# A change to a kernel

A Trainium2 kernel in raw Bass. Each change is traced through the code before it is run; then its result is given, and at the end why.

## The inputs

From the reference program:

~~~python
D_MODEL = 1024
BATCH = 1
SEQ = 512
DEPTH = 2
GRID_W = 64
CTX_LEN = 256
N_MOD = 9
D_FF = 2816
MACARON = 0.5
A_HEADS = 8
QK_NOPE = 64
QK_ROPE = 32
V_DIM = 64
Q_RANK = 384
KV_RANK = 256
A_WIDTH = A_HEADS * V_DIM
ATTN_SCALE = 1.0 / math.sqrt(QK_NOPE + QK_ROPE)
ROPE_BASE = 10000.0
Q_BLOCK = 128
CHUNK = 128
B_GROUPS = 4
B_GROUP_CH = 128
B_WIDTH = B_GROUPS * B_GROUP_CH
OFF_KV = Q_RANK
OFF_KR = Q_RANK + KV_RANK
OFF_B = OFF_KR + QK_ROPE
IN_E = OFF_B + 2 * B_WIDTH
CONV_W = 31
LN_EPS = 1e-5
RMS_EPS = 1e-6
ALPHA = (2 * DEPTH) ** 0.25
BETA = (8 * DEPTH) ** -0.25
N_EVEN = (DEPTH + 1) // 2
N_ODD = DEPTH // 2
_first_inputs = first_inputs
_narrow_inputs = first_inputs
DEPTH_2 = 1
GLA_HEADS = 4
GLA_DK = 128
GLA_DV = 128
GLA_RANK = 16
GLA_TAU = 16.0
GLA_CHUNK = 16
DIL_PATTERNS = ((128, 1), (512, 4), (2048, 16))
DIL_GROUPS = 3
DIL_HEADS = 4
DIL_DH = 128
DIL_BLOCK = 128
N_GROUPS = 4
EXPERTS_PER_GROUP = 8
N_EXPERTS = N_GROUPS * EXPERTS_PER_GROUP
TOP_K = 2
def setup_inputs(seed=0):
    out = dict(first_inputs(seed))
    for name, value in second_inputs(seed + 1).items():
        if name != "x":
            out[name + "_2"] = value
    return out
def setup_inputs(seed=0):
    import zlib
    import numpy as np
    out = dict(_drawn_inputs(seed))
    spreads = {}
    factors = {'gla_out_norm_g_2': 3.579,
     'dil_q_norm_g_2': 8.0,
     'dil_k_norm_g_2': 8.0,
     'b_branch_gate_2': 8.0,
     'b_router_group_2': 6.793,
     'b_router_expert_2': 6.36,
     'norm2_g_2': 2.827}
    for name, (base, spread) in spreads.items():
        noise = np.random.default_rng([zlib.crc32(name.encode()), seed]).standard_normal(out[name].shape)
        drawn = base * np.exp(spread * noise) if base else spread * noise
        out[name] = jnp.asarray(drawn.astype(out[name].dtype))
    for name, factor in factors.items():
        out[name] = (out[name] * factor).astype(out[name].dtype)
    return out
~~~

## The kernel

This version passes the check below. Parts that the changes do not touch are left out, as marked.

~~~python
import math
from contextlib import ExitStack
import concourse.bass as bass
from concourse import mybir
P = 128
ACT = mybir.ActivationFunctionType
ALU = mybir.AluOpType
AXX = mybir.AxisListType.X
F32 = mybir.dt.float32
F32R = mybir.dt.float32r
U32 = mybir.dt.uint32
I32 = mybir.dt.int32
D = 1024
KD = D // P
S = 512
# ... lines 16 to 25 left out
HEADS = 8
# ... lines 27 to 38 left out
EXPERTS = 32
# ... lines 40 to 42 left out
SLOTS = 4
# ... lines 44 to 86 left out
class WeightRing:
# ... lines 88 to 90 left out
        self.used = {}
    def plan(self, bodies, tail, source, per=SLOTS):
        self.sections.append((self.total, per, bodies, tail, source))
        self.total += per * bodies + tail
    def _load(self, sp, n, i, r):
        base, per, _, _, source = self.sections[n]
# ... lines 97 to 100 left out
        elif base + per * i + r >= SLOTS:
            before = base + per * i + r - SLOTS
# ... lines 103 to 110 left out
        for n, (base, per, bodies, tail, _) in enumerate(self.sections):
# ... lines 112 to 129 left out
    def ahead(self, sp, *used):
# ... lines 131 to 133 left out
        base, per, bodies, tail, _ = self.sections[self.entered - 1]
# ... lines 135 to 170 left out
def plan_weights(k):
# ... lines 172 to 227 left out
    def merge(view, i, r):
# ... lines 229 to 247 left out
def load_and_modulate(k, chosen, gate_rows):
    nc, a, W = k.nc, k.a, k.weights
    NT = T0 // P
    with ExitStack() as st:
# ... lines 252 to 275 left out
        def _(sp):
            for name in FIRST:
                sp.dma_start(vec[COLUMN[name]:COLUMN[name] + KD, 0, :], k.flat[name]).then_inc(s_first, 16)
            sp.dma_start(k.ident[:], a["k_ident"]).then_inc(s_con, 16)
# ... lines 280 to 283 left out
        def _(pool):
            pool.memset(k.ones[:], 1.0).then_inc(s_clear, 1)
# ... lines 286 to 301 left out
        def _(pe):
# ... lines 303 to 324 left out
            pe.transpose(half(6)[:, 512 - 2 * KD:512], vec[0:2 * KD, 0, :], k.ident[0:2 * KD, 0:2 * KD]).then_inc(s_vt, 1)
# ... lines 326 to 378 left out
        def _(dve):
# ... lines 380 to 410 left out
            dve.wait_ge(s_vc, 2)
# ... lines 412 to 417 stand in the diff
        for at, width in halves:
# ... lines 419 to 421 left out
def ffn_stage(k, name, l, s, idx, segments, extra=None, norm=None, gate=None):
    nc, W = k.nc, k.weights
    T = sum(n for _, _, n in segments)
# ... lines 425 to 428 left out
    with ExitStack() as st:
# ... lines 430 to 447 left out
        G, U, Y = k.PS[0:2], k.PS[2:4], k.PS[0:2]
        CREDIT = 2
        @block.sync
        def _(sp):
            def used(first, n):
# ... lines 453 to 466 left out
        def _(pe):
# ... lines 468 to 513 left out
            def columns(i, n, steps):
                before = sum(extras_of(n, extra)[:steps[0]])
                for q in range(before, before + sum(extras_of(n, extra)[c] for c in steps)):
                    pe.wait_ge(s_acc, i * (A * KD * conds) + (q + 1) * KD * conds)
                    for half in range(2):
                        j = i * (2 * A) + (2 * (extra.first + q) + half)
                        for w in range(conds):
                            out = cols[:, j:j + 1, w] if isinstance(j, int) else cols[:, bass.ds(j, 1), w]
                            ins = pe.matmul(out, acc[:, q % slots, w, half * P:(half + 1) * P], k.ones[:, 0:1], start=True, stop=True)
                    ins.then_inc(s_col, 1)
            if gate:
                chosen, rows = gate
# ... lines 526 to 531 stand in the diff
        @block.scalar
        def _(act):
# ... lines 534 to 537 left out
            def group(i, n, last=False):
                for c in range(n + 4):
                    if c < n:
                        for b in range(2):
                            f = 2 * (c // 2) + b
                            if c % 2 == 0:
# ... lines 544 to 546 left out
                                act.activation(tmp[:, b, :], G[b][:, 0:T], ACT.Silu).then_inc(s_silu, 1)
# ... lines 548 to 569 left out
        def _(dve):
# ... lines 571 to 576 left out
            def group(i, n, last=False):
                for c in range(n + 4):
                    for b in range(2):
# ... lines 580 to 589 left out
                        elif c % 2:
                            dve.wait_ge(s_silu, i * FG + (f + 1))
                            dve.wait_ge(s_tile, i * (2 * CH) + (2 * c + b + 1))
                            dve.tensor_tensor(tmp[:, b, :], tmp[:, b, :], U[b][:, 0:T], ALU.mult).then_inc(s_mul, 1)
                            dve.wait_ge(s_fhi, i * FG + (f + 1))
                            dve.tensor_tensor(f_lo[:, f, :], tmp[:, b, :], f_hi[:, f, :].bitcast(F32), ALU.subtract).then_inc(s_flo, 1)
                    before = sum(extras_of(n, extra)[:c])
# ... lines 597 to 661 left out
class Boundary:
    def __init__(self, k, st, name, ledger, columns, bufs, operand, keeps=True, **changed):
# ... lines 664 to 668 left out
        self.base = dict(ledger.done)
# ... lines 670 to 675 stand in the diff
    def wait(self, eng, what, n, u):
# ... lines 677 to 679 left out
    def wait_added(self, eng, n, u):
        self.wait(eng, "added", n, u)
    def wait_columns(self, eng):
        eng.wait_ge(self.ledger.cols, self.nth)
    def bank(self, u, m):
        r = 4 * u + m % 3
        return self.k.PS[r // 2][:, 512 * (r % 2):512 * (r % 2) + HALF]
# ... lines 687 to 690 left out
        return self.source[:, kk, HALF * u:HALF * u + HALF]
# ... lines 692 to 700 stand in the diff
        self.wait(act, "centred", kk + 1, u)
# ... lines 702 to 720 left out
    def dve_centre(self, dve, u, kk):
        if kk == 0:
            self.wait(dve, "mean", 1, u)
# ... lines 724 to 730 left out
    def dve_rs(self, dve, u):
        self.wait(dve, "var", 1, u)
# ... lines 733 to 791 left out
class Activated(Boundary):
# ... lines 793 to 795 left out
    def wait_added(self, eng, n, u):
        eng.wait_ge(self.finished, n)
# ... lines 798 to 806 left out
    def act_square(self, act, u, kk):
        self.wait(act, "centred", kk + 1, u)
        if u and kk == 0:
            self.wait(act, "var", 1, 0)
        self.inc(act.activation(self.sq[:, kk, :], self.x(u, kk), ACT.Square), "squared", u)
    def dve_rs(self, dve, u):
        self.wait(dve, "var", 1, u)
# ... lines 814 to 829 left out
        self.inc(dve.tensor_tensor(self.h_lo[:, kk, at], self.z[:, kk % 4, :], self.h_hi[:, kk, at].bitcast(F32), ALU.subtract), "lo", u)
class Twice(Boundary):
# ... lines 832 to 841 left out
    def act_square(self, act, u, kk):
        if u and kk == 0:
            self.wait(act, "var", 2, 0)
# ... lines 845 to 856 left out
    def dve_rs_again(self, dve, u):
        self.wait(dve, "var", 2, u)
# ... lines 859 to 881 left out
class Opening:
    def region(self, w, c):
        return w[:, SLOT * (c % 2):SLOT * (c % 2) + SLOT]
    def pe_head(self, pe, nb, during):
        k = self.k
        for u in range(2):
            for c in range(2):
                hi, lo = (wide(self.region(w, c)) for w in (self.w_hi, self.w_lo))
# ... lines 890 to 895 stand in the diff
                        bank = k.PS[2 * c + b][:, 512 * u:512 * u + HALF]
# ... lines 897 to 901 left out
class Ffn(Opening):
# ... lines 903 to 916 left out
        self.loads = 2 + FGS * self.per + len(group_loads(FREST, extra))
# ... lines 918 to 929 left out
    def sync(self, sp):
        def used(first, n):
# ... lines 932 to 938 left out
    def pe_columns(self, pe, i, n, steps):
        before = sum(extras_of(n, self.extra)[:steps[0]])
# ... lines 941 to 956 left out
    def pe_chunk(self, pe, i, n, c, x_ready=None):
        k = self.k
        G, U, Y = k.PS[0:2], k.PS[2:4], k.PS[0:2]
        pe.wait_ge(self.s_lo, i * CH + (c + 1))
        rows = KD if c < n else n
        hi, lo = (wide(self.region(w, c), 256, rows) for w in (self.w_hi, self.w_lo))
        x_hi, x_lo = (self.h_hi, self.h_lo) if c < n else (self.f_hi, self.f_lo)
        bank = (Y if c >= n else U if c % 2 else G)
# ... lines 965 to 1026 left out
    def act_gate(self, act, i, c, halves=False):
        k = self.k
        for b in range(2):
            f = 2 * (c // 2) + b
            tmp = self.tmp[:, b, :]
            if c % 2 == 0:
# ... lines 1033 to 1035 left out
                G = by_bank(k.PS[b]) if halves else k.PS[b][:, 0:S]
                act.activation(split_halves(tmp) if halves else tmp, G, ACT.Silu).then_inc(self.s_silu, 1)
# ... lines 1038 to 1040 left out
    def act_group(self, act, i, n, last=False, first=False, tail=False):
# ... lines 1042 to 1069 left out
    def dve_gate(self, dve, i, c, halves=False):
        k = self.k
        for b in range(2):
# ... lines 1073 to 1076 left out
            cut, U = (split_halves(tmp), by_bank(k.PS[2 + b])) if halves else (tmp, k.PS[2 + b][:, 0:S])
# ... lines 1078 to 1089 left out
    def dve_modulation(self, dve, i, n, c):
        before = sum(extras_of(n, self.extra)[:c])
# ... lines 1092 to 1105 left out
    def dve_group(self, dve, i, n, last=False, first=False, tail=False, between=lambda c: None):
# ... lines 1107 to 1134 left out
class Projection:
# ... lines 1136 to 1140 left out
        self.loads = 4
    PIECES = 2
# ... lines 1143 to 1150 left out
    def bank(self, nb, u, x):
        return self.k.PS[0][:, 512 * x + HALF * u:512 * x + HALF * u + HALF] if x < 2 else nb.bank(u, x)
# ... lines 1153 to 1160 left out
    def dve_first(self, dve, x):
# ... lines 1162 to 1173 left out
        hi, lo = (wide(self.region(w, 0)) for w in (self.w_hi, self.w_lo))
# ... lines 1175 to 1203 left out
class Convolution(Opening):
    def __init__(self, k, st, name, bufs, base, Y, out, tmp, diag):
# ... lines 1206 to 1210 left out
        self.s_diag, self.s_tap, self.s_acc, self.s_out = sem("diagonals"), sem("taps"), sem("sums"), sem("convolved")
        self.loads = 8
# ... lines 1213 to 1228 left out
        hi, lo = (wide(self.region(w, c)) for w in (self.w_hi, self.w_lo))
# ... lines 1230 to 1237 left out
    def bank(self, m):
        return self.k.PS[m % 4][:, 512:1024]
    def pe_taps(self, pe, m):
# ... lines 1241 to 1243 left out
        if m >= 4:
            pe.wait_ge(self.s_out, m - 3)
# ... lines 1246 to 1249 left out
    def act_diagonals(self, act, upto):
        for n in range(self.n_diag, upto):
# ... lines 1252 to 1254 left out
            act.activation(self.diag[:, n % 8, :], self.k.ident[:], ACT.Copy, scale=self.wdw((n - self.first_diag[m]) * KD + m)).then_inc(self.s_diag, 1)
# ... lines 1256 to 1300 left out
    def dve_taps(self, dve, q, during):
# ... lines 1302 to 1305 left out
        last = {}
        for step in range(TAPS - min(ON_PE[m] for m in pair)):
            for m in pair:
# ... lines 1309 to 1314 left out
                else:
                    dve.wait_ge(self.s_acc, last[m])
# ... lines 1317 to 1322 left out
    def dve_out(self, dve, tiles):
        for m in tiles:
            dve.wait_ge(self.s_tap, self.first_diag[m + 1])
            dve.tensor_tensor(self.out[:, m, 0:S], self.bank(m), self.out[:, m, 0:S], ALU.add).then_inc(self.s_out, 1)
# ... lines 1327 to 1344 left out
class Halves:
# ... lines 1346 to 1351 left out
        self.loads = 4
# ... lines 1353 to 1367 left out
    def pe_half(self, pe, before, nb, u, during):
        for j, c in enumerate(self.ORDER[u]):
            pe.wait_ge(self.s_lo[c], 1)
            hi, lo = (wide(self.region(part, c)) for part in range(2))
            def step(b, kk):
# ... lines 1373 to 1375 left out
                if kk == KD - 1:
# ... lines 1377 to 1382 stand in the diff
                    step(1, kk)
# ... lines 1384 to 1392 left out
class Gates(Opening):
    def __init__(self, k, st, name, bufs, base, out):
# ... lines 1395 to 1397 left out
        self.s_hi, self.s_lo, self.s_tile, self.s_out = sem("weights_hi"), sem("weights_lo"), sem("tiles"), sem("gates")
        self.loads = 2
# ... lines 1400 to 1408 left out
    def act_out(self, act):
        for m in range(4):
            act.wait_ge(self.s_tile, m + 1)
            act.activation(split_halves(self.out[:, m, :]), by_bank(self.k.PS[m]), ACT.Silu).then_inc(self.s_out, 1)
        act.wait_ge(self.s_out, 4)
def centre_and_square(dve, nb, u, during=lambda kk: None):
# ... lines 1415 to 1420 left out
def scale_and_split(dve, nb, u, during=lambda kk: None):
# ... lines 1422 to 1428 left out
    def __init__(self, nb, gate, order, bank, following, first=0, done=None, free=(4, 6), sums=(3, 4, 1), adds=None):
        self.nb, self.gate, self.order, self.bank, self.following, self.first = nb, gate, order, bank, following, first
# ... lines 1431 to 1456 left out
        nb, following = self.nb, self.following
# ... lines 1458 to 1473 left out
        nb, m = self.nb, self.order[u][x]
# ... lines 1475 to 1510 left out
        nb = self.nb
# ... lines 1512 to 1520 left out
        nb, following = self.nb, self.following
# ... lines 1522 to 1541 left out
        nb, following = self.nb, self.following
# ... lines 1543 to 1564 left out
        self.nb, self.following, self.after, self.order = nb, following, after, [list(range(KD))] * 2
# ... lines 1566 to 1581 left out
        nb = self.nb
# ... lines 1583 to 1595 left out
        nb, after = self.nb, self.after
# ... lines 1597 to 1612 left out
def trunk(k, room, operand, gates):
    nc, W = k.nc, k.weights
    with ExitStack() as st:
# ... lines 1616 to 1623 left out
        def base(stage):
            at.append(at[-1] + stage.loads)
            return stage
        of_col = lambda n, first=0: k.col[:, COLUMN[n] + first:COLUMN[n] + first + KD]
        n01 = Modulated(k, st, "n01", ledger, 0, 2, 8, norm_bufs, operand)
        n02 = Modulated(k, st, "n02", ledger, 1, 0, 16, norm_bufs, operand)
# ... lines 1630 to 1636 stand in the diff
            conv_out = convolved.enter_context(nc.sbuf_tensor("trunk_convolved", [P, KD, S], F32))
            spare = [convolved.enter_context(nc.sbuf_tensor(f"trunk_spare{i}", [P, SLOT], F32R)) for i in range(2)]
# ... lines 1639 to 1647 left out
        last = base(Gates(k, st, "g_gates", in_bufs, at[-1], gates))
        cn.source, cn.finished = conv_out, conv.s_out
# ... lines 1650 to 1667 left out
        def _(pool):
# ... lines 1669 to 1673 left out
            for kk in range(KD):
                n10.pool_rescale(pool, kk)
            to_back.pool(pool)
            to_three.pool(pool)
# ... lines 1678 to 1683 stand in the diff
            def through(stage, over):
# ... lines 1685 to 1700 left out
            to_back.pe_first_half(pe)
# ... lines 1702 to 1707 stand in the diff
            out.act_first(act, 0)
# ... lines 1709 to 1714 left out
            n01.wait(act, "tiles", 2, 1)
# ... lines 1716 to 1734 left out
        def _(dve):
# ... lines 1736 to 1765 left out
            n10.wait_kept(dve)
# ... lines 1767 to 1771 left out
def running_sum(dve, k, T, m, wait_tile, done):
# ... lines 1773 to 1775 left out
    before = k.X[:, 0, 0:T] if m == 1 else k.x_sum[:, 0:T]
    dve.tensor_tensor(k.x_sum[:, 0:T], before, k.X[:, m, 0:T], ALU.add).then_inc(done, 1)
# ... lines 1778 to 1780 left out
class InputNorm:
    def __init__(self, k, st, segments, z, squares, idx):
# ... lines 1783 to 1788 left out
        (self.s_mean, self.s_cen, self.s_sq, self.s_var, self.s_rs, self.s_root, self.s_cols, self.s_z, self.s_rescaled, self.s_chain,
         self.s_acc) = (
            sem("mean"), sem("centred"), sem("squared"), sem("var"), sem("rs"), sem("root"), sem("columns"), sem("scaled"), sem("rescaled"),
            sem("chain"), sem("square_sums"))
        self.mu, self.var = k.PS[0][:, 0:T0], k.PS[1][:, 0:T0]
    BY_DVE = 4
    def steps(self):
# ... lines 1796 to 1804 stand in the diff
            if kk >= self.BY_DVE:
                ins = pe.matmul(self.var[:, S:T0], self.k.ones[:], self.sq[:, kk % 2, S:T0], start=kk == self.BY_DVE, stop=kk == KD - 1)
            ins.then_inc(self.s_var, 1)
            if kk == self.BY_DVE:
                pe.wait_ge(self.s_acc, self.BY_DVE - 1)
                pe.matmul(self.var[:, S:T0], self.k.ones[:], self.ssq, start=False, stop=False)
# ... lines 1811 to 1831 left out
        for which, _, _ in self.segments:
# ... lines 1833 to 1839 left out
    def dve_centre(self, dve):
# ... lines 1841 to 1846 left out
        dve.tensor_scalar(self.R[:], self.var, 1.0 / D, LN_EPS, ALU.mult, ALU.add).then_inc(self.s_rs, 1)
# ... lines 1848 to 1876 left out
class Parts:
# ... lines 1878 to 1882 left out
        self.loads, self.ready = [], ready or loaded
# ... lines 1884 to 1890 left out
        for n, (x, kt) in enumerate(sources):
# ... lines 1892 to 1899 left out
    def chunk(self, kt=KD, cols=256):
# ... lines 1901 to 1906 left out
        x_hi, x_lo, _ = self.rhs[0]
        kt = self.rows[chunk]
        hi, lo = (wide(w[:, chunk % 2, :], 256, kt) for w in (self.w_hi, self.w_lo))
# ... lines 1910 to 1926 left out
        x_hi, x_lo, _ = self.rhs[0]
# ... lines 1928 to 1937 left out
        x_hi, x_lo, _ = self.rhs[0]
# ... lines 1939 to 1959 left out
    PIECES = 2
    def wait_chunk(self, pe, s, chunk, kk):
        last = self.PIECES - 1
        if chunk == 0 and kk % (self.rows[0] // self.PIECES) == 0:
            pe.wait_ge(s.w_lo, kk * self.PIECES // self.rows[0] + 1)
        elif chunk and kk == 0:
            pe.wait_ge(s.w_lo, chunk + 1 + last)
# ... lines 1967 to 1970 left out
    def product(self, chunk, m, source=0, first=False, width=S):
        x_hi, x_lo, at = self.rhs[source]
        kt = self.rows[chunk]
        hi, lo = (wide(w[:, chunk % 2, :], 256, kt) for w in (self.w_hi, self.w_lo))
        def pe_part(pe, bank, s):
            for kk in range(kt):
                self.wait_chunk(pe, s, chunk, kk)
                if first and source == 0 and self.loads:
# ... lines 1979 to 1983 left out
                ins = split_product(pe, bank, hi[:, kk, m * P:(m + 1) * P], lo[:, kk, m * P:(m + 1) * P],
# ... lines 1985 to 1991 stand in the diff
    by_dve = [j for j, job in enumerate(jobs) if job.dve]
# ... lines 1993 to 1995 left out
    with ExitStack() as st:
# ... lines 1997 to 2000 left out
        if parts:
            s.x_hi, s.x_lo, s.w_hi, s.w_lo = sem("x_hi"), sem("x_lo"), sem("w_hi"), sem("w_lo")
            s.x_loads = [sem(f"x_load{n}") for n in range(len(parts.loads) // 2)]
# ... lines 2004 to 2041 left out
        def _(sp):
# ... lines 2043 to 2048 left out
            elif used:
                k.weights.ahead(sp, *[(lambda i, r, u=u: (s.out, u[SLOTS * i + r])) for u in used])
        @block.tensor
        def _(pe):
            if loads and pe_needs_loads:
                pe.wait_ge(s.load, 16 * len(loads))
            def bank_free(pe, j):
                if j >= banks:
                    if jobs[j - banks].dve:
                        pe.wait_ge(s.dve, count(by_dve, j - banks))
                    else:
# ... lines 2060 to 2065 stand in the diff
                if tail and j == 1:
# ... lines 2067 to 2072 stand in the diff
                chunk_hi(act, 0)
                if norm:
# ... lines 2075 to 2078 left out
                if tail:
                    tail.act_logs(act)
# ... lines 2081 to 2086 left out
            for j, job in enumerate(jobs):
                if tail and j == 0:
                    act.wait_ge(tail.s_done, ST)
# ... lines 2090 to 2159 left out
def even_mixer(k, room):
    nc, a = k.nc, k.a
    BOTH = [(0, 0, S), (1, S, C)]
    with ExitStack() as st:
# ... lines 2164 to 2174 left out
        later = [(g, a["e_sgu_g"].partition_broadcast(P), s_sgu), (b, a["e_sgu_b"].partition_broadcast(P), s_sgu),
# ... lines 2176 to 2178 left out
        with ExitStack() as inner:
# ... lines 2180 to 2251 left out
            for m in range(4):
# ... lines 2253 to 2259 stand in the diff
        with ExitStack() as heads:
            sb = lambda n, shape: heads.enter_context(nc.sbuf_tensor(n, shape, F32))
            QT, KT = sb("QT", [P, HEADS, S]), sb("KT", [P, HEADS, T0])
            V = heads.enter_context(nc.sbuf_tensor("V", [P, T0 // P, HEADS, 2 * VD], F32R))
            even_heads(k, QT, KT, V, AB, CQ, CKV, KR, UT, VT, WS, BS, rope, swap, s_heads)
            latent_attention(k, QT, KT, V, AB, *PT)
def even_heads(k, QT, KT, V, AB, CQ, CKV, KR, UT, VT, WS, BS, rope, swap, loaded):
    nc, a = k.nc, k.a
    QUAD = HEADS // 2
    with ExitStack() as st:
        sb = lambda n, shape: st.enter_context(nc.sbuf_tensor(n, shape, F32))
        WST, t1, QR = sb("WST", [P, 4, P]), sb("rot", [P, 2, S]), sb("q_rope", [P, 2, S])
        jobs = []
# ... lines 2273 to 2278 left out
        def swap_key(pe, bank, s):
            pe.wait_ge(loaded, 64)
            return pe.matmul(bank[NOPE:QK, 0:S], swap[NOPE:QK, NOPE:QK], KR[NOPE:QK, 0, 0:S], start=True, stop=True)
        jobs.append(Job(swap_key, dve=rotate(KR[NOPE:QK, 0, 0:S], NOPE, QK, 0)))
# ... lines 2283 to 2340 left out
        jobs.append(Job(turn, act=lambda act, bank, s: act.activation(WST[:].rearrange("p g i -> p (g i)"), bank[:, 0:512], ACT.Copy)))
# ... lines 2342 to 2354 left out
        def spread(pool, s):
            pool.wait_ge(s.dve, 1)
# ... lines 2357 to 2363 stand in the diff
    N = NK * HEADS
    with ExitStack() as st:
# ... lines 2366 to 2374 left out
        T = lambda n: k.PS[2][:, 512 * (n % 2):512 * (n % 2) + 512]
# ... lines 2376 to 2378 left out
        def _(pe):
            def scores(n):
# ... lines 2381 to 2384 left out
                    ins = pe.matmul(k.PS[n % 2][:, at:at + w], QT[0:QK, h, q * P:(q + 1) * P], KT[0:QK, h, at:at + w], start=True, stop=True)
# ... lines 2386 to 2391 stand in the diff
                if n >= 2:
                    pe.wait_ge(s_lo, n - 1)
                for q in range(4):
                    ins = pe.transpose(T(n)[:, q * P:(q + 1) * P], Pr(4 * h + q)[:, kt * P:(kt + 1) * P], k.ident[:])
                ins.then_inc(s_t, 1)
            def pv(n):
# ... lines 2398 to 2408 left out
                else:
# ... lines 2410 to 2415 stand in the diff
                h, kt = divmod(n, NK)
                if kt < 4 and h + 1 < HEADS:
                    scores(4 * h + 4 + kt)
                if n < N:
# ... lines 2420 to 2425 stand in the diff
                dve.wait_ge(s_sc, n + 1)
# ... lines 2427 to 2499 left out
def second_block(k, room, out, stop):
    nc = k.nc
    k.h_dram = [nc.dram_tensor(f"normed_input{i}", (P, KD, S), F32R).ap() for i in range(2)]
    with ExitStack() as st:
        R, OG = (room[:, at:at + GH * S].rearrange("p (h t) -> p h t", h=GH) for at in (0, GH * S))
        with ExitStack() as early:
            alibi_room = early.enter_context(nc.sbuf_tensor("alibi_room", [P, 2 * KD * S], F32))
        with ExitStack() as inner:
            operand = [inner.enter_context(nc.sbuf_tensor(f"operand_{n}", [P, KD, S], F32R)) for n in ("hi", "lo")]
# ... lines 2509 to 2512 left out
            tail = ScanTail(k, OG)
# ... lines 2514 to 2533 left out
class Decays:
# ... lines 2535 to 2538 left out
        self.before = {g: sb(f"decay_before_in_{g}", [P, N]) for g in self.LEVELS}
        self.behind = {g: sb(f"decay_behind_in_{g}", [P, N]) for g in self.LEVELS}
# ... lines 2541 to 2544 left out
    def dve_products(self, dve, link, Z):
# ... lines 2546 to 2552 left out
        for g in self.LEVELS[1:]:
            half = self.whole[g // 2][:].rearrange("p (n u) -> p n u", u=2)
            spread = lambda u: half[:, :, u:u + 1].broadcast_to([P, GH * NCH // g, g // 2])
            before, behind = ([cut(x[m], g) for m in (g // 2, g)] for x in (self.before, self.behind))
# ... lines 2557 to 2566 left out
def linear_attention(k, operand, R, OG, tail):
    nc, a = k.nc, k.a
    with ExitStack() as st:
# ... lines 2570 to 2579 left out
        with ExitStack() as inner:
# ... lines 2581 to 2626 left out
            def levels(h):
                def dve_part(dve, bank, s):
# ... lines 2629 to 2636 left out
                    for g, q, kk in ((2, q_pair, k_pair), (4, q_quad, k_quad)):
                        tokens = lambda x: x.rearrange("p (n c i) -> p n c i", c=g, i=GC)
                        among = lambda x, u: x.rearrange("p (n u c i) -> p n u c i", u=2, c=g, i=GC)[:, :, u, :, :]
                        dve.tensor_tensor(tokens(q[:, h, :]), among(Q[:, h, :], 1), decays.of(decays.before[g], h, g, 1), ALU.mult)
                        ins = dve.tensor_tensor(tokens(kk[:, h, :]), among(KE[:, h, :], 0), decays.of(decays.behind[g], h, g, 0), ALU.mult)
                    return ins
                return dve_part
            for of_act, of_dve in ((query, summed), (key, levels)):
                for h in range(GH):
                    if h % 2 == 0:
# ... lines 2647 to 2653 stand in the diff
                                 (masks[:], a["k_chunk_masks"].rearrange("w p q -> p w q"))],
                          later_loads=[(kept.bitcast(F32), part[:].bitcast(F32), s_kept) for kept, part in zip(k.h_dram, operand)])
        gla_scan(k, dict(near=(Q, K), behind=KE, pair=(q_pair, k_pair), quad=(q_quad, k_quad), tile=(Z, E)), V, decays.whole[8], masks, R, OG, tail)
# ... lines 2657 to 2687 left out
def gla_scan(k, parts, V, of_tile, masks, R, OG, tail):
# ... lines 2689 to 2691 left out
    with ExitStack() as st:
# ... lines 2693 to 2695 left out
        tail.first = sb("first_roots", [P, 2, GH, P])
# ... lines 2697 to 2699 left out
        s_sq, s_sum, s_ln, s_gated = sem("squared"), tail.s_sum, tail.s_ln, tail.s_gated
# ... lines 2701 to 2706 left out
        (q_near, k_near), behind, (q_pair, k_pair), (q_quad, k_quad), (q_tile, k_tile) = (
            parts[n] for n in ("near", "behind", "pair", "quad", "tile"))
        heads = lambda x, t: x[:, :, tok(t)]
        @block.tensor
        def _(pe):
# ... lines 2712 to 2746 left out
            def sums(t):
# ... lines 2748 to 2750 left out
                pe.matmul(tail.sums(t), k.ones[:], sq[:, t % 2, :, :].rearrange("p h t -> p (h t)"), start=True, stop=True).then_inc(s_sum, 1)
# ... lines 2752 to 2815 left out
def dilated_projection(k, operand, dil, tail):
    nc, a = k.nc, k.a
    w = a["w_in_2"][0]
    with ExitStack() as st:
        sb = lambda n, shape: st.enter_context(nc.sbuf_tensor(n, shape, F32))
        parts = Parts(k, st, "d_in", ready=operand)
# ... lines 2822 to 2825 left out
        jobs, summed, scaled = [], [], []
# ... lines 2827 to 2862 left out
        for g in range(GROUPS):
            for dst, name in ((dil["q"], "dil_q_norm_g_2"), (dil["k"], "dil_k_norm_g_2")):
                for m in range(4):
# ... lines 2866 to 2871 left out
                    pending = now
# ... lines 2873 to 2879 stand in the diff
    N = GH * ST
# ... lines 2881 to 2884 left out
    with ExitStack() as st:
# ... lines 2886 to 2900 left out
        T = lambda j: k.PS[2][:, 512 * (j % 2):512 * (j % 2) + 512]
        O = lambda n: k.PS[3][:, 512 * (n % 2):512 * (n % 2) + P]
        @block.tensor
        def _(pe):
            def scores(n):
# ... lines 2906 to 2911 stand in the diff
                    pe.matmul(B(j)[:, 0:kn * P], dil["q"][g * GH + h][:, t * P:(t + 1) * P], dil["k"][g * GH + h][:, k0 * P:(k0 + kn) * P],
                              start=True, stop=True).then_inc(s_sc, 1)
            def turn(n, c):
# ... lines 2915 to 2920 left out
                for i in range(len(part)):
                    ins = pe.transpose(T(j)[:, i * P:(i + 1) * P], SC[:, n % 3, (4 * c + i) * P:(4 * c + i + 1) * P], k.ident[:])
                ins.then_inc(s_t, 1)
            def output(n, c):
# ... lines 2925 to 2928 left out
                for i, (g, kt) in enumerate(tiles[t][4 * c:4 * c + 4]):
                    x = 4 * c + i
                    ins = pe.matmul(O(n), dil["v"][:, g, kt, h * P:(h + 1) * P], PT[:, n % 2, x * P:(x + 1) * P],
# ... lines 2932 to 2937 stand in the diff
                if n + 2 < N:
# ... lines 2939 to 2941 left out
                for c in range(max(turns, outputs)):
                    if c < turns:
# ... lines 2944 to 2949 stand in the diff
            dve.tensor_scalar(rqs[:], rqs[:], P ** -0.5, None, ALU.mult).then_inc(s_rq, 1)
# ... lines 2951 to 3017 left out
def merge_branches(k, OG, OA, MX):
    nc = k.nc
    b = norm_columns(k, "b_branch_gate_2")
    with ExitStack() as st:
        sb = lambda n, shape: st.enter_context(nc.sbuf_tensor(n, shape, F32))
        G, t1 = sb("branch_gates", [P, 2, 2, S]), sb("branch_tmp", [P, 2, S])
        parts = Parts(k, st, "merge", (OG, GH), (OA, GH), loaded=k.h_dram)
        jobs, gate_job = [], {}
        for c in range(4):
            pair = (2 * c, 2 * c + 1)
            for x in range(2):
                w = parts.chunk()
                for m in pair:
                    def gate(act, bank, s, m=m, x=x):
                        if m >= 2:
                            act.wait_ge(s.dve, 4 * (m // 2 - 1) + m % 2 + 2 * x + 1)
                        return act.activation(G[:, m % 2, x, :], bank[:, 0:S], ACT.Sigmoid, bias=b(KD * x + m))
                    gate_job[m, x] = len(jobs)
                    jobs.append(Job(parts.product(w, m % 2, first=m == 0 and x == 0), act=gate, chunk=w))
            for x in range(2):
                w = parts.chunk(GH)
                for m in pair:
                    def mix(dve, bank, s, m=m, x=x):
                        dve.wait_ge(s.act, s.acts_before(gate_job[m, x]))
                        if x == 0:
                            return dve.tensor_tensor(MX[:, m, :], bank[:, 0:S], G[:, m % 2, 0, :], ALU.mult)
# ... lines 3044 to 3050 stand in the diff
    k.rows_dram = nc.dram_tensor("normed_rows", (S, D), F32).ap()
# ... lines 3052 to 3074 left out
def project_and_route(k, MX, XR, XG, gates, last_gates, pairs, ids, tokens):
# ... lines 3076 to 3078 left out
    with ExitStack() as st:
# ... lines 3080 to 3084 left out
        before, eid, gid = sb("rt_before", [P, P]), sb("rt_expert_ids", [P, EXPERTS]), sb("rt_gid", [P, EXPERTS])
# ... lines 3086 to 3092 left out
        hot, both, sel = sb("rt_hot", [P, 2, ST, EXPERTS]), sb("rt_both", [P, ST, EXPERTS]), sb("rt_sel", [P, 2, ST, EXPERTS])
# ... lines 3094 to 3102 left out
        s_whi, s_wlo, s_xhi, s_xlo, s_out, s_add, s_xg, s_sq, s_sum, s_ss, s_var, s_root, s_rt = (
# ... lines 3104 to 3110 left out
        bank = lambda m: k.PS[m % 4][:, 0:512]
# ... lines 3112 to 3115 left out
        PIECES = 2
        pieces = lambda n: [slice(SLOT * x // PIECES, SLOT * (x + 1) // PIECES) for x in range(PIECES)] if n == 0 else [slice(0, SLOT)]
        @block.sync
        def _(sp):
# ... lines 3120 to 3123 left out
            sp.dma_start(before[:], a["k_before"]).then_inc(s_ld, 16)
# ... lines 3125 to 3135 left out
        def _(pe):
            def logits(m):
                if m == 0:
                    pe.wait_ge(s_ld, 16 * 7)
                pe.wait_ge(s_xg, m + 1)
# ... lines 3141 to 3146 stand in the diff
                if m >= 4:
                    pe.wait_ge(s_add, m - 3)
# ... lines 3149 to 3155 left out
                ins.then_inc(s_out, 1)
# ... lines 3157 to 3190 left out
        def _(act):
            def chunk_hi(n):
                raw = W.take(act)
                if n >= 2:
                    act.wait_ge(s_out, 2 * n - 2)
# ... lines 3196 to 3228 left out
        def _(dve):
# ... lines 3230 to 3245 left out
            for m in range(KD):
                dve.wait_ge(s_out, m + 1)
# ... lines 3248 to 3344 left out
def experts(k, XR, XG, pairs, ids, tokens, gates, last_gates, out):
    nc = k.nc
    raw, landed = k.raw, k.raw_landed
    with ExitStack() as st:
# ... lines 3349 to 3375 left out
        XP, G, U, Y, HP = k.PS[0], k.PS[1][:, 0:512], k.PS[1][:, 512:1024], k.PS[2], k.PS[3][:, 0:512]
# ... lines 3377 to 3381 left out
        def _(sp):
            def loads(m, u, chunks):
# ... lines 3384 to 3449 left out
        def _(pe):
# ... lines 3451 to 3488 left out
            def step(m, u, more=True):
# ... lines 3490 to 3499 left out
                up(U, m, u, UP[0])
                up(U, m, u, UP[1], 1 if more else 3)
            for j in range(2 * ST):
                t, half = divmod(j, 2)
                for c in range(4):
                    ins = pe.transpose(XRT(j)[:, c * P:(c + 1) * P], k.X[:, 4 * half + c, t * P:(t + 1) * P], k.ident[:])
                ins.then_inc(s_xr, 1)
# ... lines 3507 to 3516 stand in the diff
            with pe.Fori(0, n) as m:
                step(m, 1)
# ... lines 3519 to 3524 stand in the diff
            for t in range(ST):
# ... lines 3526 to 3531 left out
        def _(act):
# ... lines 3533 to 3539 left out
            def turned_x(m, u):
# ... lines 3541 to 3543 left out
                act.activation(x_hi[:, u % 2, :, :], XP[:].rearrange("p (k s) -> p k s", k=KD), ACT.Copy).then_inc(s_xh, 1)
            def silu(m, u):
# ... lines 3546 to 3548 left out
                act.activation(SL[:], G, ACT.Silu).then_inc(s_silu, 1)
# ... lines 3550 to 3594 left out
        def _(dve):
# ... lines 3596 to 3604 left out
            def hidden(m, u):
# ... lines 3606 to 3610 left out
                dve.tensor_tensor(HE[:].rearrange("p (f q) -> p q f", f=4), by_rows(SL[:]), by_rows(U), ALU.mult).then_inc(s_he, 1)
# ... lines 3612 to 3675 left out
def build(nc, a, out, stop=None):
# ... lines 3677 to 3686 left out
    for name, _ in VECTORS:
        if name not in k.flat:
            k.flat[name] = flat(a[name], "o (k p) -> (o k) p")
    with ExitStack() as st:
        sb = lambda n, shape, dt=F32: st.enter_context(nc.sbuf_tensor(n, shape, dt))
        k.ident, k.ones = sb("ident", [P, P]), sb("ones", [P, P])
# ... lines 3693 to 3701 left out
        k.PS = [st.enter_context(nc.psum_tensor(f"banks{i}", [P, 1024], F32)) for i in range(4)]
# ... lines 3703 to 3751 left out
    parts = [x[..., :first], x[..., first:]]
# ... lines 3753 to 3770 left out
~~~

## The check

Each version is built for the chip and then run in the instruction-level simulator with its race detector on. The run must end, and the outputs must be finite and agree with the reference within bounds. A version can fail by a data race, a semaphore race, a deadlock, NaN or inf, wrong values, a read of memory that it has not written, or a refusal by the build. The simulator fills memory that was never written with NaN and refuses most reads of bytes that still belong to an earlier tile. The race detector takes semaphore waits and drains, with what follows from them, as order. Queue order serves between TensorE's matmuls and transposes, except in the row-tile case below; on another engine it does not order a compute instruction's write after an earlier compute instruction's read, whatever the distance. It also counts as data races, when nothing orders them, two engines on one PSUM bank and 32-partition quadrant, reads included; two matmuls from different row tiles of one tiling mode into one bank and quadrant; and two Pool instructions in which different Q7 cores both read or both write the same 16 partitions, the cores being counted from each operand's start partition. A wait on an engine's compute instruction covers its earlier compute instructions. Most reads of SBUF or PSUM bytes last written under another tensor's name are refused, padding included.

## Change 1, to the kernel above

~~~diff
--- before.py
+++ after.py
@@ -412,6 +412,11 @@
             finish_modulation(dve, link, k.mod[0], cols, k.b_mod(0), 0, 2, 2)
             dve.wait_ge(s_done, 2 * FIRST_MOD)
             link(dve.tensor_copy(gate_rows[:, 512:1024], half(5)))
+def idle_products(k, pe, bank, n):
+    for _ in range(n):
+        pe.matmul(bank[:, 0:P], k.ident[:], k.ones[:], start=True, stop=True)
+def unread(k):
+    return k.PS[2][:, 7 * P:]
 def split_product(pe, bank, w_hi, w_lo, x_hi, x_lo, halves, start, stop):
     passes = ((w_hi, x_hi), (w_hi, x_lo), (w_lo, x_hi))
     for n, (w, x) in enumerate(passes):
@@ -526,6 +531,7 @@
                 for m in range(KD):
                     ins = pe.matmul(cols[:, 8 * (idx + 2) + m, :], rows[0:34, m * P:(m + 1) * P], chosen[0:34, :], start=True, stop=True)
                 ins.then_inc(s_gcol, 1)
+            idle_products(k, pe, G[0], 6)
             with pe.Fori(0, FGS) as i:
                 group(i, FG)
             group(FGS, FREST)
@@ -670,6 +676,7 @@
         for n, count in STEPS.items():
             ledger.done[n] += changed.get(n, count)
         ledger.norms += 1
+        self.idle = dict(mean=0, var=0, lo=(0, 0))
         self.nth = ledger.norms
         self.kept_before = ledger.n_kept
         ledger.n_kept += KD if keeps else 0
@@ -692,9 +699,14 @@
     def half(self, u):
         return slice(HALF * u, HALF * u + HALF)
     def pe_mean(self, pe, u):
+        if u == 0 and self.idle["mean"]:
+            self.wait_added(pe, KD - 2, u)
+            idle_products(self.k, pe, self.bank(u, 2), self.idle["mean"])
         self.wait(pe, "summed", KD - 1, u)
         self.inc(pe.matmul(self.sums(u)[0], self.k.ones[:], self.k.x_sum[:, self.half(u)], start=True, stop=True), "mean", u)
     def pe_var(self, pe, u):
+        if u == 0:
+            idle_products(self.k, pe, self.bank(u, 0), self.idle["var"])
         self.wait(pe, "acc", KD - 1, u)
         self.inc(pe.matmul(self.sums(u)[1], self.k.ones[:], self.ssq, start=True, stop=True), "var", u)
     def act_square(self, act, u, kk):
@@ -890,6 +902,8 @@
                 at = nb.half(u)
                 pe.wait_ge(self.s_lo, c + 1)
                 nb.wait_added(pe, KD, u if c == 0 else 1)
+                if c == 0:
+                    idle_products(k, pe, k.PS[0][:, 512 * u:], nb.idle["lo"][u])
                 for kk in range(KD):
                     nb.wait(pe, "lo", kk + 1, u)
                     for b in range(2):
@@ -1377,6 +1391,7 @@
                     nb.inc(ins, "tiles", u)
             if j == 0:
                 before.wait_added(pe, KD, u)
+                idle_products(nb.k, pe, nb.bank(u, 0), before.idle["lo"][u])
                 for kk in range(KD):
                     before.wait(pe, "lo", kk + 1, u)
                     step(0, kk)
@@ -1630,7 +1645,13 @@
         n10 = Modulated(k, st, "n10", ledger, 1, 1, 24, norm_bufs, operand, of_col("o_b_out"))
         cn = Activated(k, st, "c_n", ledger, (of_col("o_ln_g"), of_col("o_ln_b")), norm_bufs, operand)
         n11 = Modulated(k, st, "n11", ledger, 1, 2, 32, norm_bufs, operand)
+        for n in (n01, n02, n10):
+            n.idle["var"] = 6
+        n10.idle["lo"] = (4, 0)
+        cn.idle["lo"] = (20, 0)
+        n11.idle.update(mean=5, lo=(4, 0))
         n12 = Twice(k, st, "n12", ledger, (of_col("ln_g", 40), of_col("ln_b", 40)), norm_columns(k, "norm1_g_2"), norm_bufs, operand)
+        n12.idle["lo"] = (20, 15)
         with ExitStack() as hidden:
             f_hi, f_lo = (hidden.enter_context(nc.sbuf_tensor(f"trunk_{n}", [P, FG, S], F32R)) for n in ("hidden_hi", "hidden_lo"))
         with ExitStack() as convolved:
@@ -1678,6 +1699,7 @@
             to_last.pool_sums(pool)
         @block.tensor
         def _(pe):
+            idle_products(k, pe, k.PS[0], 14)
             out.pe_first(pe, n01)
             out.pe_rest(pe, n01, lambda u, x, kk: to_one.pe_in_tail(pe, u, x, kk))
             to_one.pe_head(pe)
@@ -1702,6 +1724,7 @@
             to_back.pe_second_half(pe)
             to_three.pe_head(pe)
             through(three, to_last)
+            idle_products(k, pe, unread(k), 5)
         @block.scalar
         def _(act):
             out.act_x(act, 0)
@@ -1796,9 +1819,11 @@
         return [(*segment, kk) for segment in self.segments for kk in range(KD)]
     def pe(self, pe):
         halves = ((0, S), (S, C))
+        idle_products(self.k, pe, unread(self.k), 5)
         for at, n in halves:
             ins = pe.matmul(self.mu[:, at:at + n], self.k.ones[:], self.k.x_sum[:, at:at + n], start=True, stop=True)
         ins.then_inc(self.s_mean, 1)
+        idle_products(self.k, pe, unread(self.k), 13)
         for kk in range(KD):
             pe.wait_ge(self.s_sq, kk + 1)
             ins = pe.matmul(self.var[:, 0:S], self.k.ones[:], self.sq[:, kk % 2, 0:S], start=kk == 0, stop=kk == KD - 1)
@@ -1985,7 +2010,7 @@
                                     x_hi[:, kk, :], x_lo[:, kk, :], self.halves(width), kk == 0, kk == kt - 1)
             return ins
         return pe_part
-def product_stage(k, name, jobs, used=(), pool=None, dve_first=None, dve_last=None, loads=(), pe_needs_loads=True, parts=None, later_loads=(), tail=None):
+def product_stage(k, name, jobs, used=(), pool=None, dve_first=None, dve_last=None, loads=(), pe_needs_loads=True, parts=None, later_loads=(), tail=None, ahead=0, behind=0):
     nc = k.nc
     banks = 4
     by_act = [j for j, job in enumerate(jobs) if job.act]
@@ -2060,6 +2085,7 @@
                         pe.wait_ge(s.act, count(by_act, j - banks))
             if norm:
                 norm.pe(pe)
+            idle_products(k, pe, unread(k), ahead)
             s.bank_free, s.bank = bank_free, lambda j: k.PS[j % banks]
             for j, job in enumerate(jobs):
                 bank_free(pe, j)
@@ -2067,6 +2093,9 @@
                     tail.pe_banks_free(pe)
                 s.now = j
                 job.pe(pe, k.PS[j % banks], s).then_inc(s.out, 1)
+            if behind:
+                bank_free(pe, len(jobs))
+                idle_products(k, pe, s.bank(len(jobs)), behind)
         @block.scalar
         def _(act):
             if parts:
@@ -2253,7 +2282,7 @@
                 if m % 2 == 0:
                     w = parts.chunk()
                 jobs.append(Job(parts.product(w, m % 2), chunk=w, act=gelu(m), dve=(statistics, centred, gained, shifted)[m]))
-            product_stage(k, "e_in", jobs, used=[0, 3, 5], parts=parts, later_loads=later)
+            product_stage(k, "e_in", jobs, used=[0, 3, 5], parts=parts, later_loads=later, ahead=26, behind=5)
         outer = st.enter_context(ExitStack())
         sb = lambda n, shape: outer.enter_context(nc.sbuf_tensor(n, shape, F32))
         AB = room[:, 0:KD * S].rearrange("p (k t) -> p k t", k=KD)
@@ -2357,7 +2386,7 @@
             for h in range(HEADS):
                 pool.tensor_copy(KT[NOPE:QK, h, :], KR[NOPE:QK, 0, :])
         product_stage(k, "e_heads", jobs, used=[[after_first, after_q], [after_kv]], pool=spread,
-                      dve_first=lambda dve, s: dve.wait_ge(loaded, 64))
+                      dve_first=lambda dve, s: dve.wait_ge(loaded, 64), ahead=4, behind=5)
 def latent_attention(k, QT, KT, V, AB, P_hi, P_lo):
     nc = k.nc
     NK = T0 // P
@@ -2386,6 +2415,8 @@
                 ins.then_inc(s_sc, 1)
             def turn(n):
                 h, kt = divmod(n, NK)
+                if kt == 0 and h in (0, HEADS - 1):
+                    idle_products(k, pe, unread(k) if h == 0 else k.PS[0][:, 7 * P:], 5)
                 if kt == 0:
                     pe.wait_ge(s_pa, 2 * h + 2)
                     pe.wait_ge(s_pd, 2 * h + 2)
@@ -2410,6 +2441,7 @@
                     low()
                     ins = high()
                 ins.then_inc(s_pv, 1)
+            idle_products(k, pe, unread(k), 4)
             for q in range(4):
                 scores(q)
             for n in range(N + LAG):
@@ -2420,6 +2452,7 @@
                     turn(n)
                 if n >= LAG:
                     pv(n - LAG)
+            idle_products(k, pe, k.PS[0][:, 7 * P:], 4)
         @block.vector
         def _(dve):
             def top(n):
@@ -2647,7 +2680,7 @@
                         w = parts.chunk()
                     jobs.append(Job(parts.product(w, h % 2), chunk=w, act=of_act(h), dve=of_dve(h)))
             jobs += parts.token_jobs(lambda t: None, lambda t: lambda act, bank, s: act.activation(V[:, t, :], bank[:, 0:S], ACT.Copy))
-            product_stage(k, "g_in", jobs, used=[0, 1, 5], parts=parts, pe_needs_loads=False,
+            product_stage(k, "g_in", jobs, used=[0, 1, 5], parts=parts, pe_needs_loads=False, ahead=6,
                           dve_first=lambda dve, s: decays.dve_prepare(dve),
                           dve_last=lambda dve, s: dve.wait_ge(s_kept, 32),
                           loads=[(WA[0:GC, :], a["w_gla_a2_2"][0]), (reset[:], a["k_reset"]),
@@ -2873,7 +2906,7 @@
                     i += 1
             jobs += parts.token_jobs(lambda t, g=g: lambda dve, bank, s: dve.tensor_copy(dil["v"][:, g, t, :], bank[:, 0:S]))
         norm(*pending)
-        product_stage(k, "d_in", jobs, used=[0, 4, 6, 10, 12, 16], parts=parts, tail=tail)
+        product_stage(k, "d_in", jobs, used=[0, 4, 6, 10, 12, 16], parts=parts, tail=tail, ahead=5, behind=5)
 ALIBI = GROUPS * GH * S
 def dilated_scores(k, dil, shared, OA):
     nc = k.nc
@@ -2906,6 +2939,8 @@
                 h, t = divmod(n, ST)
                 for g in range(GROUPS):
                     j = GROUPS * n + g
+                    if j == 4:
+                        idle_products(k, pe, unread(k), 5)
                     if j >= 4:
                         pe.wait_ge(s_bias, j - 3)
                     k0, kn = keys[t][g][0], len(keys[t][g])
@@ -2932,6 +2967,7 @@
                                     start=x == 0, stop=x == len(tiles[t]) - 1)
                 if c == lumps[t] - 1:
                     ins.then_inc(s_o, 1)
+            idle_products(k, pe, unread(k), 5)
             scores(0)
             scores(1)
             for n in range(N + 1):
@@ -2944,6 +2980,7 @@
                         turn(n, c)
                     if c < outputs:
                         output(n - 1, c)
+            idle_products(k, pe, unread(k), 4)
         @block.vector
         def _(dve):
             dve.wait_ge(s_root, 2)
@@ -3044,7 +3081,7 @@
                         s.link(dve, dve.tensor_tensor(t1[:, m % 2, :], bank[:, 0:S], G[:, m % 2, 1, :], ALU.mult))
                         return dve.tensor_tensor(MX[:, m, :], t1[:, m % 2, :], MX[:, m, :], ALU.add)
                     jobs.append(Job(parts.product(w, m % 2, 1 + x, first=m == 0), dve=mix, chunk=w))
-        product_stage(k, "merge", jobs, used=[0], parts=parts)
+        product_stage(k, "merge", jobs, used=[0], parts=parts, ahead=26, behind=5)
 EMPTY = 1 << 15
 def mixture(k, MX, out):
     nc, a = k.nc, k.a
@@ -3141,6 +3178,7 @@
                 ins = pe.matmul(LOGITS, WR[:, m, :], MX[:, m, :], start=m == 0, stop=m == KD - 1)
                 if m == KD - 1:
                     ins.then_inc(s_lg, 1)
+            idle_products(k, pe, bank(0), 14)
             for m in range(KD):
                 if m:
                     pe.wait_ge(s_wlo, m // 2 + PIECES)
@@ -3507,10 +3545,12 @@
             pe.wait_ge(s_xra, ST)
             pe.wait_ge(s_xrd, ST)
             turn_x(0, 0)
+            idle_products(k, pe, G, 20)
             pe.wait_ge(s_xl, 1)
             up(G, 0, 0, GATE[0])
             up(G, 0, 0, GATE[1], 3)
             turn_x(0, 1)
+            idle_products(k, pe, U, 12)
             up(U, 0, 0, UP[0])
             up(U, 0, 0, UP[1])
             n = last_pair(pe)
@@ -3519,6 +3559,7 @@
                 step(m, 2)
             step(n, 1, more=False)
             turn_h(n, 2)
+            idle_products(k, pe, XP, 11)
             down(n, 2, DOWN[0])
             down(n, 2, DOWN[1])
             pe.wait_ge(s_hot, 1)
~~~

### Trace

1. Hunks in order.
- `idle_products`: n matmuls `ident.T @ ones` into `bank[:, 0:P]`, start and stop set, no semaphore. `unread(k)` is `k.PS[2][:, 896:1024]`, the upper bank of PS[2].
- ffn_stage: 6 into `G[0]` (PS[0] columns 0:128) before the loop.
- Boundary: `idle` dict; `pe_mean` into `bank(0,2)`; `pe_var` into `bank(0,0)`.
- Opening.pe_head: into PS[0] at column 512u. Halves.pe_half: into `nb.bank(u,0)`.
- trunk: counts set; 14 into PS[0] at the start, 5 into `unread` at the end.
- InputNorm.pe: 5 and 13 into `unread`.
- product_stage: `ahead` into `unread`, `behind` into `s.bank(len(jobs))`; set for e_in, e_heads, g_in, d_in, merge.
- latent_attention: `unread` at the start and at `turn(0)`; PS[0] 896:1024 at h=7 and at the end.
- dilated_scores: `unread` at j=4, start, end.
- project_and_route: 14 into `bank(0)`. experts: into G, U, XP.

2. Operands. `k.ident` and `k.ones` are [128,128] F32 in SBUF; each output is 128 fp32 columns inside one bank. `ones` is written by `pool.memset`, `ident` by a DMA, both in load_and_modulate, ahead of every new call. No increments are added, so no semaphore count shifts. The Trainium skill page "PSUM — Partial Sum Buffer" warns that a first matmul clears the written bits of the whole bank, and that two engines collide per bank and quadrant even at disjoint columns. Both are tested below; each idle write covers all four quadrants.

3. InputNorm. `mu` is PS[0][:, 0:768], `var` is PS[1][:, 0:768]; the open group is in PS[1], the idle writes in PS[2], so no bits are lost. `ahead` precedes job 0 on PE. The jobs on PS[2] write it afterwards in queue order, and their readers follow `s.out`. In d_in a tail is active at the start (`tail.act_logs`, `pe_banks_free` at j=1). The location of `tail.sums` is left out.

4. `behind`. With J jobs, `bank_free(pe, J)` waits for the reader of job J-4, the last user of PS[J%4]: `s.dve` if it has a DVE part, else `s.act`. The real jobs rely on the same reasoning only if DVE finishes after ACT; in e_in the last four jobs carry both `gelu(m)` and a DVE part, whose bodies are left out. In merge, 32 jobs: J%4=0, job 28 is a `mix`, which reads `bank` on DVE alone, and the `s.dve` wait covers it.

5. latent_attention, opening. `T(n)` is PS[2] lower for even n, upper for odd n, so `unread` shares the bank of odd T. Idle writes before `scores(0)` and at `turn(0)` precede `turn(1)`, the first write of the upper bank; its readers follow `s_t`. Closed by PE queue order.

6. latent_attention, h=7. NK=6, so `turn(42)`. Is PS[0] upper (score columns 512:768) still being read? `scores(n)` writes PS[n%2]. `scores(28..31)` are issued at n=36..39, where h=6, kt<4. The last PS[0] user is score 30. The idle writes at `turn(42)` stand before `pe.wait_ge(s_pa, 2*h+2)` and `s_pd`, so the waits in force are those of `turn(36)` (14, head 6, scores 24..27) and those inside `scores(31)`. With two buffers, `scores(31)` needs only score 29 released. Score 30's readers (DVE `top` after `s_sc`, the exponent) are then covered only if `wait_ge(s_lo, n-1)` in `turn(41)`, value 40, or a wait in `pv`, follows them in the readers' program order. `s_lo` 40 belongs to transposed tile 39, issued in the trip of `scores(31)`, one trip after `scores(30)`. Whether ACT and DVE handle score 30 before tile 39 is in left-out lines. A natural interleave puts `top(30)` near trip 38 or 39, with its exponent slightly later; the margin is one trip. The question stays open.

7. latent_attention, end. `turn(42)` waited for `s_pa` and `s_pd` at 16, meaning all probabilities of head 7 are written, so PS[0]'s reads are over. The final four writes are closed by these two waits.

8. dilated_scores. T is as in step 5. `scores(0)` covers j=0..2 and `scores(1)` j=3..5, both before any `turn`; the writes at the start and at j=4 precede all use of T. `B(j)` is left out; four buffers (`s_bias, j-3`) fit PS[0] and PS[1], since PS[2] and PS[3] hold T and O. At the end, `output(N-1, c)` reads PT, which is the copy out of T, so it must wait for these copies; the last output precedes the idle writes. The waits in `output` are left out, but the data dependence requires them.

9. Boundary. `bank(u,m)`: r=4u+m%3, so `bank(0,0)` is PS[0] lower, `bank(0,2)` PS[1] lower, `bank(1,0)` PS[2] lower. For n11, `wait_added(pe, 6, 0)` covers tiles up to the sixth added; m=2 and m=5 use that bank, m=6,7 use r=0,1. In natural order it closes; the order is left out. The wait is weaker than the following `summed` 7, which needs the added tiles, so it makes no cycle. `pe_var` idle follows `pe_mean(0)`, which waited for `summed` 7, the sum including tile 7, so tile 6 in `bank(0,0)` has been read. `sums(u)` is left out; r=3 and r=7 are the free banks.

10. pe_head and pe_half. The idle write goes to the bank that the next real matmul opens with start, after `wait_added(pe, KD, u)`. It moves the first write ahead of `wait(pe, "lo", 1, u)` only. For n10, n11 (u=0), PS[0] lower held tiles already added. For n12, u=1 writes PS[0] upper, r=1, tiles of half 0, added before. For cn, `wait_added` is `wait_ge(finished, 8)`, all `dve_out` done.

11. Block starts. ffn_stage writes PS[0] after the gate columns; where `cols` lies is left out. trunk and project_and_route write PS[0] lower first; `LOGITS` has no open group yet. The trunk's final `unread` is PS[2] upper, r=5, which `act_out` reads through `by_bank(PS[2])` if `to_last` includes Gates; there tile 2 is read after `s_tile` 3. `through(three, to_last)` precedes, and whether the Gates matmuls run on PE inside it, over r=5, is left out.

12. experts. G is written after `s_xra` and `s_xrd` reach ST, so XRT is drained. U is PS[1] upper, a separate bank from G, so G's group and the Silu read are untouched. XP idle follows `up` matmuls that consumed `x_hi`, `x_lo` of the last `turn_x`; those waits (`s_xl`) cover XP's readers.

13. Weighing. No build fault, count change or cleared accumulation shows in the printed lines. The choices of target track the bank maps closely: h=7 avoids odd T, `behind` reuses `bank_free`. The riskiest accesses are PS[0] upper at `turn(42)`, which only `pe.wait_ge(s_lo, n - 1)` can close, and the trunk's final `unread`. No printed line proves either races. The forecast is a pass, with a PSUM bank race as the main alternative.

Verdict before the run: it passes the check (chance of passing: 62 in 100).

### Result

The version failed with a data race.

~~~text
PsumBankConflict: PSUM bank conflict (core 0): Activation READ(banks2) and the earlier PE WRITE(banks2) both use PSUM bank 5, partitions 0-31, and nothing orders them: the earlier instruction is PE instruction #11549 and engine Activation is only synchronized with PE instructions through #11541.
Prior Instruction I-15519 :  PE Matmult out=[dt.float32@banks2_set+896:[[1024, 128], [1, 128]]] in=[dt.float32@ones_set:[[128, 128], [1, 128]], dt.float32@ident_set:[[128, 128], [1, 128]]] start_tensor_calc=True stop_tensor_calc=True tile_size=(128, 128) tile_position=(0, 0) 
Current Instruction I-16928 : ACT Activation wait:S[g_gates_tiles]>=3 out=[dt.float32@room_set+1024:[[4336, 128], [1, 512]]] in=[dt.float32@banks2_set:[[1024, 128], [512, 2], [1, 256]], 0, 1, 0] func=ActivationFunctionType.Silu  update:S[g_gates_gates]++1
~~~

## Trying a fix

Step 11 left this open. The trunk's last `idle_products(k, pe, unread(k), 5)` writes `banks2` from column 896, bank 5. `act_out` at m=2 waits for `g_gates_tiles` 3, then its Silu reads both banks of PS[2], 4 and 5. That wait covers PE only through #11541; the reported write is #11549. The gap of eight fits three closing matmuls of the fourth tile and the five idle ones. Nothing orders the added writes against the read, and run early they could destroy gate sums. The four Silu calls read all eight banks, so another bank without a wait does not help. The repair must hold PE until those reads end. `s_out` counts them: 4 covers every bank and leaves no increment uncounted. No other printed call shows this slip for certain.

~~~diff
--- before.py
+++ after.py
@@ -1725,4 +1725,5 @@
             to_three.pe_head(pe)
             through(three, to_last)
+            pe.wait_ge(last.s_out, 4)
             idle_products(k, pe, unread(k), 5)
         @block.scalar
~~~

The wait puts all four gate reads before the idle writes. No cycle is expected: `act_out` needs only gate tiles, whose matmuls likely all precede this point, as the instruction gap suggests. No count or space changes, and `last` is likely still the Gates object. The main risk is a second fault in later stages: in `d_in`, `ahead` writes PS[2] before `tail.pe_banks_free`, and the banks of `tail.sums` are not printed. A pass remains likelier. Chance of passing: 77 in 100.

The patched version passed the check.

The run confirms that the new wait removes the reported conflict; it was not run on a chip. The patch adds more order than needed: for bank 5 `s_out` 3 suffices, so "must hold PE until those reads end" is too strong, and overlap with the fourth Silu is lost. "could destroy gate sums" is false: columns 896:1024 miss the sums, and PE issues the idle matmuls after the matmuls that form the sums. "likely" marked guesses about left-out lines.

## Why change 1 failed

The Trainium skill page "PSUM — Partial Sum Buffer" gives the rule: two engines on one bank and quadrant must be ordered, even at disjoint columns. Before the change, no later PE write of the trunk's block touched this bank, so `s_tile` was enough. A chip would be harmed if the accesses overlap in time: `PSUM_COLLISION`, status 1004, and mostly wrong data for the colliding reader.

The trace in hindsight. Step 11 named the pair, then dropped it: "whether the Gates matmuls run on PE inside it, over r=5, is left out". Printed lines point to the bank: `class Gates(Opening)` inherits `pe_head`, unless left-out lines replace it, whose `k.PS[2 * c + b][:, 512 * u:512 * u + HALF]` at c=1, b=0, u=1 is PS[2] upper.

The link from `to_last` to `last` and any PE wait inside `through` are unprinted. The idle writes are the block's last PE instructions and carry no increment, so `wait_ge(self.s_tile, m + 1)` cannot cover them, and no printed PE wait on the Gates stage's `s_out` precedes them.

Step 13 ("No printed line proves either races") named no closing line for this access, yet forecast a pass. It also listed first the PS[0] upper write at `turn(42)` from step 6; the patched version keeps that write and the detector accepted it. Its claim that "only" `pe.wait_ge(s_lo, n - 1)` can close that write has no support, since step 6 had also named a wait in `pv`.

To carry over. When filler matmuls are added, list every ACT or DVE access that may still be pending on the target PSUM bank and quadrant, whatever its columns, and look for an order between the two, such as a PE wait that follows from that access; a name such as `unread` describes columns, not the bank.
